# A change to a kernel

A Trainium2 kernel in Tile for eight cores. Each change is traced through the code before it is run; then its result is given, and at the end why.

## The inputs

From the reference program:

~~~python
D_MODEL = 1024
BATCH = 1
SEQ = 512
DEPTH = 2
N_MIXERS = 2
N_SGU_LAYERS = (DEPTH + 1) // 2
N_SWA_LAYERS = DEPTH // 2
CHUNK = 128
SGU_WIDTH = 2 * D_MODEL
SGU_GROUPS = 16
SGU_GROUP_DIM = SGU_WIDTH // SGU_GROUPS
HEAD_DIM = 64
N_HEADS = D_MODEL // HEAD_DIM
N_KV_HEADS = 4
KV_GROUP = N_HEADS // N_KV_HEADS
WINDOW = 128
BLOCK = WINDOW
REL_BUCKETS = 32
REL_MAX_DIST = 128
D_FF = 2816
CONV_WIDTH = 3
EPS = 1e-6
kernel_name = "hybrid_sgu_swa_convffn"
_drawn_inputs = setup_float32
def setup_float32(seed: int = 0) -> dict:
    key = jax.random.key(0)
    ks = jax.random.split(key, 20)
    f32 = jnp.float32
    nrm = lambda k, shape, scale: jax.random.normal(k, shape, f32) * scale
    return {
        "x": nrm(ks[0], (BATCH, SEQ, D_MODEL), 1.0),
        "mix_norm": 1.0 + nrm(ks[1], (DEPTH, D_MODEL), 0.05),
        "ffn_norm": 1.0 + nrm(ks[2], (DEPTH, D_MODEL), 0.05),
        "sgu_w_in": nrm(ks[3], (N_SGU_LAYERS, D_MODEL, 2 * SGU_WIDTH), D_MODEL ** -0.5),
        "sgu_v_gain": 1.0 + nrm(ks[4], (N_SGU_LAYERS, SGU_WIDTH), 0.05),
        "sgu_w_s": nrm(ks[5], (N_SGU_LAYERS, SGU_GROUPS, CHUNK, CHUNK), CHUNK ** -0.5),
        "sgu_b_s": 1.0 + nrm(ks[6], (N_SGU_LAYERS, SGU_GROUPS, CHUNK), 0.05),
        "sgu_w_out": nrm(ks[7], (N_SGU_LAYERS, SGU_WIDTH, D_MODEL), SGU_WIDTH ** -0.5),
        "attn_w_qkv": nrm(ks[8], (N_SWA_LAYERS, D_MODEL, (N_HEADS + 2 * N_KV_HEADS) * HEAD_DIM), D_MODEL ** -0.5),
        "attn_q_gain": 1.0 + nrm(ks[9], (N_SWA_LAYERS, HEAD_DIM), 0.05),
        "attn_k_gain": 1.0 + nrm(ks[10], (N_SWA_LAYERS, HEAD_DIM), 0.05),
        "attn_sinks": nrm(ks[11], (N_SWA_LAYERS, N_HEADS), 0.5),
        "attn_w_o": nrm(ks[12], (N_SWA_LAYERS, N_HEADS * HEAD_DIM, D_MODEL), (N_HEADS * HEAD_DIM) ** -0.5),
        "rel_bias": nrm(ks[13], (REL_BUCKETS, N_HEADS), 0.5),
        "ffn_w_up": nrm(ks[14], (DEPTH, D_MODEL, 2 * D_FF), D_MODEL ** -0.5),
        "ffn_conv_w": nrm(ks[15], (DEPTH, CONV_WIDTH, 2 * D_FF), CONV_WIDTH ** -0.5),
        "ffn_conv_b": nrm(ks[16], (DEPTH, 2 * D_FF), 0.02),
        "ffn_w_down": nrm(ks[17], (DEPTH, D_FF, D_MODEL), D_FF ** -0.5),
    }
def setup_float32(seed=0):
    import zlib
    import numpy as np
    out = dict(_drawn_inputs(seed))
    spreads = {}
    factors = {'sgu_v_gain': 2.731,
     'attn_q_gain': 8.0,
     'attn_k_gain': 8.0,
     'attn_sinks': 64.0,
     'ffn_conv_b': 3.251}
    for name, (base, spread) in spreads.items():
        noise = np.random.default_rng([zlib.crc32(name.encode()), seed]).standard_normal(out[name].shape)
        drawn = base * np.exp(spread * noise) if base else spread * noise
        out[name] = __import__('jax').numpy.asarray(drawn.astype(out[name].dtype))
    for name, factor in factors.items():
        out[name] = (out[name] * factor).astype(out[name].dtype)
    return out
def setup_inputs():
    return {k: jnp.asarray(v).astype(jnp.bfloat16) for k, v in setup_float32(0).items()}
~~~

## The kernel

This version passes the check below. Parts that the changes do not touch are left out, as marked.

~~~python
import math
import numpy as np
import ml_dtypes
import concourse.bass as bass
from concourse import mybir
BF = mybir.dt.bfloat16
F32 = mybir.dt.float32
HF = mybir.dt.float16
ACT = mybir.ActivationFunctionType
ALU = mybir.AluOpType
AXX = mybir.AxisListType.X
G8 = [list(range(8))]
ALL = ("core_a", "core_b", "hbm")
NQ = 4
EPS = 1e-6
NOSYNC = mybir.DependencyInfo(mybir.DependencyClass.NoSync, mybir.DependencyReason.DATA)
FS = 352
BIAS = 2.0
NEG = -1e30
def input_shard_spec():
    return {
        "sgu_v_gain": (None, ALL),
        "sgu_w_s": (None, ALL, None, None),
        "sgu_b_s": (None, ALL, None),
        "sgu_w_out": (None, ALL, None),
        "attn_sinks": (None, ALL),
        "attn_w_o": (None, ALL, None),
        "rel_bias": (None, ALL),
        "ffn_w_down": (None, ALL, None),
    }
def _consts():
    bf = ml_dtypes.bfloat16
    ident = np.eye(128, dtype=bf)
    sel = np.zeros((128, 16), bf)
    for p in range(128):
        sel[p, p % 16] = 1
    mask = np.triu(np.ones((128, 128))).astype(bf)
    ones = np.full((128, 128), 1.0 / 1024, bf)
    blk = np.zeros((128, 128), bf)
    blk[:64, :64] = 1.0 / 64
    blk[64:, 64:] = 1.0 / 64
    return ident, np.concatenate([sel, ident, mask, ones, blk], axis=1)
def _onehot():
# ... lines 44 to 48 left out
    bucket = np.where(n < max_exact, n, large).astype(np.int32)
    oh = np.zeros((33, 384), ml_dtypes.bfloat16)
    for col in range(384):
        d = 255 - col
        if 0 <= d < 128:
            oh[bucket[d], col] = 1
        else:
            oh[32, col] = 1
    return oh
class Sched:
    def __init__(self, rot, make, loose):
        self.loose, self.bias = loose, 0.0
        self.ops, self.rot, self.make, self.T = [], rot, make, {}
        self.writers, self.readers, self.users, self.ready = {}, {}, {}, {}
    def op(self, eng, dur, fn, r=(), w=(), lat=0.08):
        i = len(self.ops)
        deps = set()
        for k in r:
            for k2, l in self.writers.get(k[:2], {}).items():
                if len(k) == 2 or k2 == k or len(k2) == 2:
                    deps.update(l)
        for k in w:
            for k2, l in self.readers.get(k[:2], {}).items():
                if len(k) == 2 or k2 == k or len(k2) == 2:
                    deps.update(l)
        tiles = set()
        for k in list(r) + list(w):
            if k[0] in self.rot:
                tiles.add(k[:2])
                self.users.setdefault(k[:2], []).append(i)
        for k in r:
            self.readers.setdefault(k[:2], {}).setdefault(k, []).append(i)
        for k in w:
            self.writers.setdefault(k[:2], {}).setdefault(k, []).append(i)
        deps.discard(i)
        t0 = max([self.ready.get(k[0], 0.0) for k in r], default=0.0)
        self.ops.append(dict(eng=eng, dur=dur, fn=fn, deps=deps, tiles=tiles, t0=t0, lat=lat, bias=self.bias))
        return i
    def run(self):
        ops, n = self.ops, len(self.ops)
        succ = [[] for _ in ops]
        for i, o in enumerate(ops):
            for d in o["deps"]:
                succ[d].append(i)
        cp = [0.0] * n
        for i in range(n - 1, -1, -1):
            o = ops[i]
            cp[i] = o["dur"] + max([cp[j] + o["lat"] for j in succ[i]], default=0.0)
        fin, free = {}, {}
        left = {k: len(u) for k, u in self.users.items()}
        kfin, held = {}, {}
        self.slots = {t: [(0.0, j) for j in range(v[0])] for t, v in self.rot.items()}
        self.nalloc = dict.fromkeys(self.rot, 0)
        self.prog = {t: [k for k in self.users if k[0] == t] for t in self.rot}
        self.tiles = {}
        ndep = [len(o["deps"]) for o in ops]
        cand = [i for i in range(n) if ndep[i] == 0]
        while cand:
            best = None
            for i in cand:
                o = ops[i]
                t = max([o["t0"], free.get(o["eng"], 0.0)] + [fin[d] + (ops[d]["lat"] if ops[d]["eng"] != o["eng"] else 0.02)
                                                             for d in o["deps"]])
                ok = True
                for k in o["tiles"]:
# ... lines 114 to 116 left out
                    if tag not in self.loose and self.prog[tag][self.nalloc[tag]] != k:
                        ok = False
                        break
                    slot = min(self.slots[tag], default=None)
                    if slot is None:
                        ok = False
                        break
                    t = max(t, slot[0])
                if not ok:
                    continue
# ... lines 127 to 129 left out
            assert best is not None, [(ops[i]["eng"], ops[i]["tiles"]) for i in cand][:20]
# ... lines 131 to 133 left out
            for k in sorted(o["tiles"]):
                if k not in self.T:
                    self.nalloc[k[0]] += 1
                    slot = min(self.slots[k[0]])
                    self.slots[k[0]].remove(slot)
                    held[k] = slot[1]
                    if (k[0], slot[1]) not in self.tiles:
                        self.tiles[k[0], slot[1]] = self.make(k[0], slot[1])
                    self.T[k] = self.tiles[k[0], slot[1]]
            fin[i] = t + o["dur"]
            free[o["eng"]] = fin[i]
            for k in o["tiles"]:
                left[k] -= self.users[k].count(i)
                kfin[k] = max(kfin.get(k, 0.0), fin[i])
                if left[k] == 0:
                    self.slots[k[0]].append((kfin[k] + 0.08, held[k]))
            if o["fn"]:
                o["fn"]()
            for j in succ[i]:
                ndep[j] -= 1
                if ndep[j] == 0:
                    cand.append(j)
        print("model end", max(fin.values()))
def kernel(tc, ins, outs):
    nc = tc.nc
    x = ins["x"][0]
    out = outs[0][0]
    pid = nc.sync.partition_id()
    ident_np, consts_np = _consts()
    ident_d = nc.inline_tensor(ident_np, name="ident_c")
    consts_d = nc.inline_tensor(consts_np, name="consts_c")
    oh_d = nc.inline_tensor(_onehot(), name="onehot_c")
    with (
        tc.sbuf_pool(name="wp", bufs=1) as wp,
# ... lines 168 to 170 left out
        tc.tile_pool(name="dr", bufs=1, space=bass.MemoryType.DRAM) as dr,
    ):
        dma = nc.sync.dma_start
        xt = [wp.tile([128, 1024], BF, name=f"xt{q}") for q in range(NQ)]
        cst = wp.tile([128, 16 + 512], BF, name="cst")
        selr = wp.tile([128, 16], BF, name="selr")
        stg = wp.tile([34, 128], BF, name="stg")
        w_vu = wp.tile([128, 16, 256], BF, name="w_vu")
        w_v, w_u = w_vu[:, 0:8, :], w_vu[:, 8:16, :]
        wins = ins["sgu_w_in"][0].rearrange("(c p) f -> p c f", p=128)
        dma(out=xt[0][:], in_=x[0:128, :])
        dma(out=cst[:], in_=consts_d[:, :])
        dma(out=stg[0:16, :], in_=ins["mix_norm"].rearrange("l (c p) -> (l c) p", p=128))
        dma(out=stg[16:32, :], in_=ins["ffn_norm"].rearrange("l (c p) -> (l c) p", p=128))
        dma(out=stg[32:34, :], in_=ins["sgu_v_gain"][0].rearrange("(c p) -> c p", p=128))
        dma(out=w_v, in_=wins[:, :, bass.ds(pid * 256 + 2048, 256)])
        cstg = wp.tile([16, FS], BF, name="cstg")
        def load_conv(l):
            for hf in range(2):
                dma(out=cstg[l * 8 + hf * 4:l * 8 + hf * 4 + 3, :],
                    in_=ins["ffn_conv_w"][l][:, bass.ds(pid * FS + hf * 2816, FS)])
                dma(out=cstg[l * 8 + hf * 4 + 3:l * 8 + hf * 4 + 4, :],
                    in_=ins["ffn_conv_b"][l:l + 1, bass.ds(pid * FS + hf * 2816, FS)])
        load_conv(0)
        load_conv(1)
        dma(out=xt[1][:], in_=x[128:256, :])
        ws = wp.tile([128, 2, 128], BF, name="ws")
        dma(out=ws[:], in_=ins["sgu_w_s"][0].rearrange("g t s -> t g s"))
        bsb = wp.tile([128, 2, 128], BF, name="bsb")
        dma(out=bsb[:], in_=ins["sgu_b_s"][0].partition_broadcast(128))
        dma(out=w_u, in_=wins[:, :, bass.ds(pid * 256, 256)])
        dma(out=xt[2][:], in_=x[256:384, :])
        dma(out=xt[3][:], in_=x[384:512, :])
        dma(out=selr[:], in_=ident_d[:, bass.ds(pid * 16, 16)])
        w_so = wp.tile([128, 2, 1024], BF, name="w_so")
        dma(out=w_so[:], in_=ins["sgu_w_out"][0].rearrange("(k p) f -> p k f", p=128))
        w_up, w_dn = [], []
        wu_v = ins["ffn_w_up"].rearrange("l (c p) f -> l p c f", p=128)
        def load_ffn(l):
            t = wp.tile([128, 8, 736], BF, name=f"w_up{l}")
            nc.gpsimd.memset(t[:, :, 704:736], 0.0)
            for hf in range(2):
                dma(out=t[:, :, hf * FS:(hf + 1) * FS],
                    in_=wu_v[l][:, :, bass.ds(pid * FS + hf * 2816, FS)])
            w_up.append(t)
            if l == 0:
                d = wp.tile([128, 3, 1024], BF, name=f"w_dn{l}")
            else:
                d = w_vu[:].rearrange("p a b -> p (a b)")[:, 0:3072].rearrange("p (k f) -> p k f", k=3)
            w_dn.append(d)
            if l == 0:
                load_dn(l)
        def load_dn(l):
            wd, d = ins["ffn_w_down"][l], w_dn[l]
            dma(out=d[:, 0:2, :], in_=wd[0:256, :].rearrange("(k p) f -> p k f", p=128))
            dma(out=d[0:96, 2, :], in_=wd[256:352, :])
        load_ffn(0)
        w_q = wp.tile([128, 8, 128], BF, name="w_q")
        w_k = wp.tile([128, 8, 128], BF, name="w_k")
        wqkv = ins["attn_w_qkv"][0].rearrange("(c p) f -> p c f", p=128)
        kvid = nc.sync.snap(pid // 2)
        dma(out=w_q[:], in_=wqkv[:, :, bass.ds(pid * 128, 128)])
        dma(out=w_k[:, :, 0:64], in_=wqkv[:, :, bass.ds(kvid * 64 + 1024, 64)])
        dma(out=w_k[:, :, 64:128], in_=wqkv[:, :, bass.ds(kvid * 64 + 1280, 64)])
        w_o = wp.tile([128, 1024], BF, name="w_o")
        dma(out=w_o[:], in_=ins["attn_w_o"][0])
        sinks_b = wp.tile([128, 2], BF, name="sinks_b")
        dma(out=sinks_b[:], in_=ins["attn_sinks"][0].partition_broadcast(128))
        relb = wp.tile([32, 2], BF, name="relb")
        dma(out=relb[:], in_=ins["rel_bias"][:, :])
        oh = wp.tile([33, 384], BF, name="oh")
        dma(out=oh[:], in_=oh_d[:, :])
        qkg = wp.tile([128, 2], BF, name="qkg")
        for hf in range(2):
            dma(out=qkg[hf * 64:(hf + 1) * 64, 0:1], in_=ins["attn_q_gain"][0].unsqueeze(1))
            dma(out=qkg[hf * 64:(hf + 1) * 64, 1:2], in_=ins["attn_k_gain"][0].unsqueeze(1))
        load_ffn(1)
        epst = wp.tile([128, 1], F32, name="epst")
        nc.gpsimd.memset(epst[:], EPS)
        mhalf = wp.tile([128, 1], F32, name="mhalf")
        nc.gpsimd.memset(mhalf[:], -0.5)
        sel = cst[:, 0:16]
        ident = cst[:, 16:144]
        tmask = cst[:, 144:272]
        ones = cst[:, 272:400]
        blk = cst[:, 400:528]
        ident16 = wp.tile([128, 128], HF, name="ident16")
        nc.vector.tensor_copy(out=ident16[:], in_=ident)
        gT = wp.tile([128, 34], F32, name="gT")
        wsT = wp.tile([128, 2, 128], BF, name="wsT")
        cw = wp.tile([128, 3, 16], F32, name="cw")
        nc.gpsimd.memset(cw[:], 0.0)
        cwm = {(l, k): wp.tile([128, 6, 128], HF, name=f"cwm{l}_{k}") for l in range(2) for k in range(4)}
        sinks = wp.tile([128, 2], F32, name="sinks")
        qkgf = wp.tile([128, 2], F32, name="qkgf")
        bias_t = wp.tile([128, 2, 256], BF, name="bias_t")
        relx = wp.tile([33, 2, 128], BF, name="relx")
        nc.gpsimd.memset(relx[:], NEG)
        gs = wp.tile([128, 2, 384], BF, name="gs")
        gd = dr.tile([2, 128 * 384], BF, name="gd")
        kT = wp.tile([128, NQ, 128], HF, name="kT")
        def buf(name, shape, dt=HF):
            return [wp.tile(shape, dt, name=f"{name}{q}") for q in range(NQ)]
# ... lines 274 to 278 left out
        R = [buf(f"R{s}_", [128, 1024]) for s in range(4)]
        A = [buf(f"A{s}_", [128, 8, 8, 16]) for s in range(3)]
        Of = buf("Of", [128, 8, 128], BF)
        shared = [t[:] for t in sqr + Of + [b for l in R + A for b in l]]
        junk_a = wp.tile([128, 1024], BF, name="junk_a")
        junk_d = wp.tile([128, 512], BF, name="junk_d")
        rot = {
# ... lines 286 to 289 left out
            "sq": (2, [128, 8, 16], HF, wk), "hg": (2, [128, 8, 16], F32, wk), "rs": (2, [128, 16], F32, wk),
            "hn": (2, [128, 8, 16], HF, wk), "a": (3, [128, 6, 130], HF, wk), "cv": (2, [128, 6, 128], HF, wk),
            "t0": (2, [128, 3, 128], HF, wk), "t1": (2, [128, 3, 128], HF, wk), "eg": (2, [128, 3, 128], F32, wk),
            "sg": (2, [128, 3, 128], HF, wk), "g": (2, [128, 3, 128], HF, wk),
            "vT": (2, [128, 128], HF, wk), "sqq": (2, [128, 256], HF, wk), "rsq": (2, [128, 256], F32, wk),
            "qn": (3, [128, 128], HF, wk), "tmp": (2, [128, 2, 256], F32, wk), "sx": (4, [128, 12], F32, wk),
            "pr": (2, [128, 2, 256], HF, wk), "dg": (2, [128, 2, 128], HF, wk), "pTs": (2, [128, 2, 256], HF, wk),
            "oT": (2, [128, 128], HF, wk), "y": (2, [128, 8, 16], BF, wk), "of": (2, [128, 128], BF, wk),
        }
        def make(tag, j):
            n, shape, dt, pool = rot[tag]
            return pool.tile(shape, dt, name=f"r_{tag}{j}")
        S = Sched(rot, make, ("bk",))
        T = S.T
        op = S.op
        S.ready.update(x0=2.6, x1=5.0, x2=7.2, x3=8.0, cst=3.0, stg=3.0, w_v=4.5, ws=5.5, bsb=5.5, w_u=6.5, w_so=10.0,
                       w_up0=13.0, w_dn0=15.0, cstg=3.0, w_q=17.0, w_k=17.5, w_o=18.0, small=19.0, w_up1=22.0,
                       selr=8.5)
        mm, act, V, G = nc.tensor.matmul, nc.scalar.activation, nc.vector, nc.gpsimd
        COL = 0.00052
        def PE(cols, fn, r, w, **k):
            op("PE", cols * COL, fn, r, w, **k)
        def AC(el, fn, r, w, extra=0.0, **k):
            op("ACT", 0.2 + el / 1400 + extra, fn, r, w, **k)
        def DV(el, fn, r, w, f=1.0, n=1, **k):
            op("DVE", n * 0.08 + el / 960 / f, fn, r, w, **k)
        def PL(el, fn, r, w, **k):
            op("POOL", 0.12 + el / 500, fn, r, w, **k)
        lnexp = []
        gelus = []
        def after(i):
            tc.add_manual_dep(i.ins, lnexp[0].ins.name, NOSYNC, reason="table")
        def exchange(kind, cc, dst, src, dk, sk, tx=0.73):
            def fn():
                s = next(sem_i)
                if kind == "a2a":
                    d, sr = dst[:], T[src][:]
                    inc = cc.remote_dma_broadcast_einops(d, sr, remote_sem=s, rearrange="R (S p) f -> S (R p) f")
                elif kind == "sq":
                    d = dst[:]
                    inc = cc.remote_dma_broadcast_einops(d, T[src][:, 2:3], remote_sem=s, repeat="R p f -> S p (R f)")
                elif kind == "of":
                    d = dst[:]
                    inc = cc.remote_dma_broadcast_einops(d, T[src][:], remote_sem=s, repeat="R (c t) f -> S (R t) c f", sizes=dict(c=8))
                else:
                    d = dst[:].rearrange("p r c t -> p r (c t)")
                    inc = cc.remote_dma_broadcast_einops(d, T[src][:].rearrange("p c t -> p (c t)"), remote_sem=s,
                                                         repeat="R p f -> S p R f")
                cc.wait_inc(s, inc, acquire=[d])
            op("POOL", 0.06, fn, [sk], [("X",) + dk], lat=0.3)
            op("XD", tx, None, [("X",) + dk, sk], [dk], lat=0.7)
        def prologue():
            pk = ("bk", "gT")
            PE(34, lambda: mm(T[pk][:, 0:34], lhsT=stg[:], rhs=ident[0:34, 0:34], start=True, stop=True),
               [("stg",), ("cst",)], [pk])
            DV(34, lambda: V.tensor_copy(out=gT[:], in_=T[pk][:, 0:34]), [pk], [("gT",)])
        def prep_sgu():
            pk = ("bk", "wsT")
            def f():
                for g in range(2):
                    mm(T[pk][:, g * 128:(g + 1) * 128], lhsT=ws[:, g, :], rhs=ident, start=True, stop=True)
            PE(256, f, [("ws",), ("cst",)], [pk])
            DV(256, lambda: V.tensor_tensor(out=wsT[:], in0=T[pk][:, 0:256].rearrange("p (g t) -> p g t", g=2),
                                            in1=tmask.unsqueeze(1).to_broadcast([128, 2, 128]), op=ALU.mult), [pk], [("wsT",)])
        def prep_conv():
            pk = ("bk", "cw")
            def f():
                for m in range(3):
                    mw = 128 if m < 2 else 96
                    mm(T[pk][0:mw, m * 16:(m + 1) * 16], lhsT=cstg[:, m * 128:m * 128 + mw],
                       rhs=ident[0:16, 0:16], start=True, stop=True)
            PE(48, f, [("cstg",), ("cst",)], [pk])
            DV(32, lambda: V.tensor_copy(out=cw[:, 0:2, :], in_=T[pk][:, 0:32].rearrange("p (m r) -> p m r", m=2)), [pk], [("cw", 0, 0)])
            DV(16, lambda: V.tensor_copy(out=cw[0:96, 2, :], in_=T[pk][0:96, 32:48]), [pk], [("cw", 0, 1)])
            cwv = cw[:].rearrange("p m (l h k) -> p l k h m", l=2, h=2)
            for l in range(2):
                for h in range(2):
                    for k in (0, 2, 1, 3):
                        PL(384, lambda l=l, k=k, h=h: G.tensor_copy(
                            out=cwm[l, k][:, 3 * h:3 * h + 3, :],
                            in_=cwv[:, l, k, h].unsqueeze(2).to_broadcast([128, 3, 128])), [("cw", 0)], [("cwm", l, (k, h))])
        def prep_attn():
            def f1():
                V.tensor_copy(out=sinks[:], in_=sinks_b[:])
                V.tensor_scalar(out=qkgf[:, 0:1], in0=qkg[:, 0:1], scalar1=0.125, scalar2=None, op0=ALU.mult)
                V.tensor_copy(out=qkgf[:, 1:2], in_=qkg[:, 1:2])
            DV(4, f1, [("small",)], [("sinks",)], n=3)
            DV(256, lambda: V.tensor_copy(out=relx[0:32, :, :], in_=relb[:].unsqueeze(2).to_broadcast([32, 2, 128])), [("small",)], [("relx",)])
            for h in range(2):
                pk = ("bk", "relx%d" % h)
                PE(384, lambda h=h, pk=pk: mm(T[pk][:, 0:384], lhsT=relx[:, h, :], rhs=oh[:], start=True, stop=True), [("relx",), ("small",)], [pk])
                DV(384, lambda h=h, pk=pk: V.tensor_copy(out=gs[:, h, :], in_=T[pk][:, 0:384]), [pk], [("gs", h)])
                op("SP", 0.1, lambda h=h: dma(out=gd[h].rearrange("(p f) -> p f", p=128), in_=gs[:, h, :]), [("gs", h)], [("gd", h)], lat=2.5)
                def f2(h=h):
                    base = gd[h, 127:128]
                    dma(out=bias_t[:, h, :], in_=bass.AP(base.tensor, base.offset, [[383, 128], [1, 256]]))
                op("SP", 0.1, f2, [("gd", h)], [("bias", h)], lat=2.5)
        def s1(q):
            ss, dk, hk = ("ss", q), ("dgx", q), ("h0", q)
            xk = (f"x{q}",)
            if q == 0:
                AC(512, lambda: act(out=junk_a[:, 0:512], in_=xt[q][:, 0:512], func=ACT.Square, scale=1.0 / 32, accum_out=T[ss][:, 0:1]),
                   [xk], [ss + (0,)])
                DV(512, lambda: V.tensor_tensor_reduce(out=junk_d[:], in0=xt[q][:, 512:1024], in1=xt[q][:, 512:1024], scale=1.0 / 1024,
                                                       scalar=EPS, op0=ALU.mult, op1=ALU.add, accum_out=T[ss][:, 1:2]),
                   [xk], [ss + (1,)])
            else:
                AC(1024, lambda: act(out=junk_a[:], in_=xt[q][:], func=ACT.Square, scale=1.0 / 32, accum_out=T[ss][:, 0:1]), [xk], [ss + (0,)])
            PL(0, lambda: G.tensor_tensor(out=T[ss][:, 2:3], in0=T[ss][:, 0:1], in1=epst[:] if q else T[ss][:, 1:2], op=ALU.add), [ss], [ss + (2,)])
            op("POOL", 0.5, lambda: G.tensor_tensor(out=T[ss][:, 3:4], in0=T[ss][:, 2:3], in1=mhalf[:], op=ALU.pow), [ss + (2,)], [ss + (3,)])
            DV(128, lambda: V.tensor_scalar(out=T[dk][:], in0=ident, scalar1=T[ss][:, 3:4], scalar2=None, op0=ALU.mult),
               [ss + (3,), ("cst",)], [dk], f=2)
            for hf in range(2):
                pk = ("bk", ("x", q, hf))
                def f(hf=hf, pk=pk):
                    for c in range(4):
                        cc_ = hf * 4 + c
                        mm(T[pk][:, c * 128:(c + 1) * 128], lhsT=xt[q][:, cc_ * 128:(cc_ + 1) * 128], rhs=T[dk][:], start=True, stop=True)
                PE(512, f, [dk, xk], [pk])
                DV(512, lambda hf=hf, pk=pk: V.tensor_tensor(
                    out=T[hk][:, hf * 4:hf * 4 + 4, :], in0=T[pk][:].rearrange("p (c t) -> p c t", c=4),
                    in1=gT[:, hf * 4:hf * 4 + 4].unsqueeze(2).to_broadcast([128, 4, 128]), op=ALU.mult), [pk, ("gT",)], [hk + (hf,)])
            vk = ("bk", ("v", q))
            def fv(hf):
                for c in range(hf * 4, hf * 4 + 4):
                    mm(T[vk][:, 0:256], lhsT=T[hk][:, c, :], rhs=w_v[:, c, :], start=(c == 0), stop=(c == 7))
            PE(1024, lambda: fv(0), [hk + (0,), ("w_v",)], [vk + (0,)])
            PE(1024, lambda: fv(1), [hk + (1,), ("w_v",), vk + (0,)], [vk + (1,)])
            sv = ("sv", q)
            def fg():
                gelus.append(act(out=vsb[q][:], in_=T[vk][:, 0:256], func=ACT.Gelu))
            AC(256, fg, [vk], [("v", q), ("gelu", 0, q)])
            AC(256, lambda: act(out=junk_a[:, 0:256], in_=vsb[q][:], func=ACT.Square, accum_out=T[sv][:, 2:3]), [("v", q)], [sv + (2,)])
            exchange("sq", cc, sqr[q], sv, ("sqr", q), sv + (2,), tx=0.05)
        def s2(q):
            hk, uk = ("h0", q), ("bk", ("u", q))
            def f(m):
                for c in range(8):
                    mm(T[uk][:, m * 128:(m + 1) * 128], lhsT=w_u[:, c, m * 128:(m + 1) * 128], rhs=T[hk][:, c, :],
                       start=(c == 0), stop=(c == 7))
            for m in range(2):
                PE(1024, lambda m=m: f(m), [hk, ("w_u",)], [uk + (m,)])
            def fg():
                gelus.append(act(out=usb[q][:], in_=T[uk][:, 0:256].rearrange("p (m t) -> p m t", m=2), func=ACT.Gelu))
            AC(256, fg, [uk], [("u", q), ("gelu", 1, q)])
        def table():
            def f():
                lnexp.append(nc.scalar.preload_act_table_set("natural_log_exp_and_others"))
                for i in gelus:
                    tc.add_manual_dep(lnexp[0].ins, i.ins.name, NOSYNC, reason="table")
            op("ACT", 1.3, f, [("gelu", 0), ("gelu", 1)], [("table",)])
        def evac(name, pks, R_, q, dk):
            t = ("partf" if name[0] == "f" else "parts", name)
            AC(512, lambda: act(out=T[t][:, 0:512], in_=T[pks[0]][:], func=ACT.Copy), [pks[0]], [t + (0,)])
            DV(512, lambda: V.tensor_copy(out=T[t][:, 512:1024], in_=T[pks[1]][:]), [pks[1]], [t + (1,)])
            exchange("a2a", cc, R_[q], t, dk, t)
        def s3(q):
            sv, vn, pk, st, ak = ("sv", (q, 1)), ("vn", q), ("bk", ("s", q)), ("s_t", q), ("act", q)
            DV(8, lambda: V.tensor_reduce(out=T[sv][:, 0:1], in_=sqr[q][:], axis=AXX, op=ALU.add), [("sqr", q)], [sv + (0,)])
            DV(1, lambda: V.tensor_scalar(out=T[sv][:, 1:2], in0=T[sv][:, 0:1], scalar1=1.0 / 2048, scalar2=EPS, op0=ALU.mult, op1=ALU.add),
               [sv + (0,)], [sv + (1,)])
            op("POOL", 0.5, lambda: G.tensor_tensor(out=T[sv][:, 3:4], in0=T[sv][:, 1:2], in1=mhalf[:], op=ALU.pow), [sv + (1,)], [sv + (3,)])
            DV(256, lambda: V.tensor_scalar(out=T[vn][:], in0=vsb[q][:], scalar1=T[sv][:, 3:4], scalar2=None, op0=ALU.mult),
               [sv + (3,), ("v", q)], [vn], f=2)
            def f():
                for g in range(2):
                    mm(T[pk][:, g * 128:(g + 1) * 128], lhsT=T[vn][:, g * 128:(g + 1) * 128], rhs=wsT[:, g, :], start=True, stop=True)
# ... lines 457 to 463 left out
                def f(n=n):
                    for k in range(2):
                        mm(T[pks[n]][:], lhsT=T[ak][:, k, :], rhs=w_so[:, k, n * 512:(n + 1) * 512], start=(k == 0), stop=(k == 1))
                PE(1024, f, [ak, ("w_so",)], [pks[n]])
            evac(("s", q), pks, R[0], q, ("R0", q))
        def rn(s, q, gcol):
            pk = ("sm", (s, q))
            h = hs[s][q]
            sq, hg, rs, hn = ("sq", (s, q)), ("hg", (s, q)), ("rs", (s, q)), ("hn", (s, q))
            def f():
                ph = T[pk][:, 0:128].rearrange("p (c t) -> p c t", c=8)
                for c in range(8):
                    mm(ph[:, c, :], lhsT=R[s][q][:, c * 128:(c + 1) * 128], rhs=sel, start=True, stop=(s > 0))
                    if s == 0:
                        mm(ph[:, c, :], lhsT=xt[q][:, c * 128:(c + 1) * 128], rhs=selr[:], start=False, stop=True)
            PE(200, f, [(f"R{s}", q)] + ([("selr",)] if s == 0 else []), [pk])
            pv = lambda: T[pk][:, 0:128].rearrange("p (c t) -> p c t", c=8)
            if s == 0:
                DV(128, lambda: V.tensor_copy(out=h[:], in_=pv()), [pk], [("h", s, q)])
            else:
                DV(128, lambda: V.tensor_tensor(out=h[:], in0=pv(), in1=hs[s - 1][q][:], op=ALU.add), [pk, ("h", s - 1, q)], [("h", s, q)])
            AC(128, lambda: act(out=T[sq][:], in_=h[:], func=ACT.Square), [("h", s, q)], [sq])
            PL(128, lambda: G.tensor_tensor(out=T[hg][:], in0=h[:], in1=gT[:, gcol:gcol + 8].unsqueeze(2).to_broadcast([128, 8, 16]), op=ALU.mult),
               [("h", s, q), ("gT",)], [hg])
            def f2():
                for c in range(8):
                    mm(T[pk][:, 128:144], lhsT=ones, rhs=T[sq][:, c, :], start=(c == 0), stop=(c == 7))
            PE(200, f2, [sq], [pk + (1,)])
            AC(16, lambda: after(act(out=T[rs][:], in_=T[pk][:, 128:144], func=ACT.Ln, bias=epst[:])), [pk + (1,), ("table",)], [rs])
            AC(16, lambda: act(out=T[rs][:], in_=T[rs][:], func=ACT.Exp, scale=-0.5), [rs], [rs])
            DV(128, lambda: V.tensor_tensor(out=T[hn][:], in0=T[hg][:], in1=T[rs][:].unsqueeze(1).to_broadcast([128, 8, 16]), op=ALU.mult),
               [hg, rs], [hn])
            exchange("ag", cc, A[s][q], hn, (f"A{s}", q), hn)
# ... lines 497 to 501 left out
                    def f(m=m, hf=hf, pk=pk):
                        m0 = hf * FS + m * 128
                        for c in range(8):
                            mm(T[pk][:, m * 128:(m + 1) * 128], lhsT=w_up[l][:, c, m0:m0 + 128], rhs=A[s][q][:, :, c, :],
                               start=(c == 0), stop=(c == 7))
# ... lines 507 to 535 left out
                def f(n=n):
                    for k in range(3):
                        kp = 128 if k < 2 else 96
                        mm(T[pks[n]][:], lhsT=T[gk][0:kp, k, :], rhs=w_dn[l][0:kp, k, n * 512:(n + 1) * 512], start=(k == 0), stop=(k == 2))
# ... lines 540 to 545 left out
                def f(m=m, w=w):
                    for c in range(8):
                        mm(T[pq][:, m * 128:(m + 1) * 128], lhsT=w[:, c, :], rhs=a[:, :, c, :], start=(c == 0), stop=(c == 7))
# ... lines 549 to 568 left out
                def f(h=h, hp=hp, pS=pS):
                    kr = kT[hp, max(q - 1, 0):q + 1, :].rearrange("p b t -> p (b t)")
                    mm(T[pS][:, k0:256], lhsT=T[qn][hp, :], rhs=kr, start=True, stop=True)
# ... lines 572 to 588 left out
            def f():
                for kb in kbs:
                    for h in range(2):
                        mm(T[pT][:, kb * 256 + h * 128:kb * 256 + (h + 1) * 128], lhsT=T[pr][:, h, kb * 128:(kb + 1) * 128],
                           rhs=T[dg][:, h, :], start=True, stop=True)
# ... lines 594 to 596 left out
            def f():
                for i, kb in enumerate(kbs):
                    mm(T[pO][:, 0:256], lhsT=vd[q - 1 + kb][:].rearrange("p a d -> p (a d)"), rhs=T[pTs][:, kb, :],
                       start=(i == 0), stop=(i == len(kbs) - 1))
# ... lines 601 to 607 left out
        def final(q):
            pk, y, of = ("sm", ("F", q)), ("y", q), ("of", q)
            def f():
                for c in range(8):
                    mm(T[pk][:, c * 16:c * 16 + 16], lhsT=R[3][q][:, c * 128:(c + 1) * 128], rhs=sel, start=True, stop=True)
            PE(200, f, [("R3", q)], [pk])
            DV(128, lambda: V.tensor_tensor(out=T[y][:], in0=T[pk][:, 0:128].rearrange("p (c t) -> p c t", c=8), in1=hs[2][q][:], op=ALU.add),
               [pk, ("h", 2, q)], [y])
            PE(128, lambda: mm(T[pk][:, 128:256], lhsT=T[y][:].rearrange("p c t -> p (c t)"), rhs=ident, start=True, stop=True), [y], [pk + (1,)])
            DV(128, lambda: V.tensor_copy(out=T[of][:], in_=T[pk][:, 128:256]), [pk + (1,)], [of])
            exchange("of", cc, Of[q], of, ("Of", q), of)
            op("SP", 0.4, lambda: dma(out=out[q * 128:(q + 1) * 128, :], in_=Of[q][:].rearrange("p c f -> p (c f)")), [("Of", q)], [("out", q)], lat=2)
        nc.scalar.preload_act_table_set("gelu_and_others")
        with tc.collective(replica_groups=G8, shared_outs=shared, sems=9 * NQ) as cc:
            sem_i = iter(cc.sems)
            prologue()
            def quarters(*fs):
                for q in range(NQ):
                    S.bias = -BIAS * q
                    for f in fs:
                        f(q)
                S.bias = 0.0
            quarters(s1, s2)
            op("SP", 0.8, lambda: load_dn(1), [("gelu", 0), ("gelu", 1)], [("w_dn1",)], lat=8.0)
            prep_sgu()
            prep_conv()
            table()
            quarters(s3)
            quarters(lambda q: rn(0, q, 16))
            quarters(lambda q: ffn(0, q, 0), lambda q: rn(1, q, 8))
            prep_attn()
            quarters(attn, lambda q: rn(2, q, 24))
            quarters(lambda q: ffn(1, q, 2), final)
            ET = mybir.EngineType
            with tc.manual_schedule(engines={ET.PE, ET.Activation, ET.DVE, ET.Pool}):
                S.run()
~~~

## The check

Each version is built for the chip and then run in the instruction-level simulator with its race detector on. The run must end, and the outputs must be finite and agree with the reference within bounds. A version can fail by a data race, a semaphore race, a deadlock, NaN or inf, wrong values, a read of memory that it has not written, or a refusal by the build. The simulator fills memory that was never written with NaN and refuses most reads of bytes that still belong to an earlier tile. Tile gives a tile its slot at its first write; tiles of one tag take their slots in the order in which the code first writes them, while other ready work may be reordered; a deadlock over slots is found when the kernel is built.

## Change 1, to the kernel above

~~~diff
--- before.py
+++ after.py
@@ -15,7 +15,7 @@
 EPS = 1e-6
 NOSYNC = mybir.DependencyInfo(mybir.DependencyClass.NoSync, mybir.DependencyReason.DATA)
 FS = 352
-BIAS = 2.0
+BIAS = 3.0
 NEG = -1e30
 def input_shard_spec():
     return {
@@ -55,6 +55,10 @@
         else:
             oh[32, col] = 1
     return oh
+LAT = {("ACT", "ACT"): 0.15, ("ACT", "DVE"): 0.142, ("ACT", "PE"): 0.17, ("ACT", "POOL"): 0.18, ("DVE", "ACT"): 0.128,
+       ("DVE", "DVE"): 0.127, ("DVE", "PE"): 0.15, ("DVE", "POOL"): 0.155, ("PE", "ACT"): 0.197, ("PE", "DVE"): 0.197,
+       ("PE", "PE"): 0.02, ("POOL", "DVE"): 0.12, ("POOL", "ACT"): 0.12, ("POOL", "POOL"): 0.106, ("POOL", "PE"): 0.15,
+       ("SP", "SP"): 0.0}
 class Sched:
     def __init__(self, rot, make, loose):
         self.loose, self.bias = loose, 0.0
@@ -93,7 +97,7 @@
         cp = [0.0] * n
         for i in range(n - 1, -1, -1):
             o = ops[i]
-            cp[i] = o["dur"] + max([cp[j] + o["lat"] for j in succ[i]], default=0.0)
+            cp[i] = o["dur"] + max([cp[j] + LAT.get((o["eng"], ops[j]["eng"]), o["lat"]) for j in succ[i]], default=0.0)
         fin, free = {}, {}
         left = {k: len(u) for k, u in self.users.items()}
         kfin, held = {}, {}
@@ -107,7 +111,7 @@
             best = None
             for i in cand:
                 o = ops[i]
-                t = max([o["t0"], free.get(o["eng"], 0.0)] + [fin[d] + (ops[d]["lat"] if ops[d]["eng"] != o["eng"] else 0.02)
+                t = max([o["t0"], free.get(o["eng"], 0.0)] + [fin[d] + LAT.get((ops[d]["eng"], o["eng"]), ops[d]["lat"])
                                                              for d in o["deps"]])
                 ok = True
                 for k in o["tiles"]:
@@ -146,7 +150,7 @@
                 left[k] -= self.users[k].count(i)
                 kfin[k] = max(kfin.get(k, 0.0), fin[i])
                 if left[k] == 0:
-                    self.slots[k[0]].append((kfin[k] + 0.08, held[k]))
+                    self.slots[k[0]].append((kfin[k] + 0.16, held[k]))
             if o["fn"]:
                 o["fn"]()
             for j in succ[i]:
@@ -158,7 +162,6 @@
     nc = tc.nc
     x = ins["x"][0]
     out = outs[0][0]
-    pid = nc.sync.partition_id()
     ident_np, consts_np = _consts()
     ident_d = nc.inline_tensor(ident_np, name="ident_c")
     consts_d = nc.inline_tensor(consts_np, name="consts_c")
@@ -177,74 +180,22 @@
         stg = wp.tile([34, 128], BF, name="stg")
         w_vu = wp.tile([128, 16, 256], BF, name="w_vu")
         w_v, w_u = w_vu[:, 0:8, :], w_vu[:, 8:16, :]
-        wins = ins["sgu_w_in"][0].rearrange("(c p) f -> p c f", p=128)
-        dma(out=xt[0][:], in_=x[0:128, :])
-        dma(out=cst[:], in_=consts_d[:, :])
-        dma(out=stg[0:16, :], in_=ins["mix_norm"].rearrange("l (c p) -> (l c) p", p=128))
-        dma(out=stg[16:32, :], in_=ins["ffn_norm"].rearrange("l (c p) -> (l c) p", p=128))
-        dma(out=stg[32:34, :], in_=ins["sgu_v_gain"][0].rearrange("(c p) -> c p", p=128))
-        dma(out=w_v, in_=wins[:, :, bass.ds(pid * 256 + 2048, 256)])
         cstg = wp.tile([16, FS], BF, name="cstg")
-        def load_conv(l):
-            for hf in range(2):
-                dma(out=cstg[l * 8 + hf * 4:l * 8 + hf * 4 + 3, :],
-                    in_=ins["ffn_conv_w"][l][:, bass.ds(pid * FS + hf * 2816, FS)])
-                dma(out=cstg[l * 8 + hf * 4 + 3:l * 8 + hf * 4 + 4, :],
-                    in_=ins["ffn_conv_b"][l:l + 1, bass.ds(pid * FS + hf * 2816, FS)])
-        load_conv(0)
-        load_conv(1)
-        dma(out=xt[1][:], in_=x[128:256, :])
         ws = wp.tile([128, 2, 128], BF, name="ws")
-        dma(out=ws[:], in_=ins["sgu_w_s"][0].rearrange("g t s -> t g s"))
         bsb = wp.tile([128, 2, 128], BF, name="bsb")
-        dma(out=bsb[:], in_=ins["sgu_b_s"][0].partition_broadcast(128))
-        dma(out=w_u, in_=wins[:, :, bass.ds(pid * 256, 256)])
-        dma(out=xt[2][:], in_=x[256:384, :])
-        dma(out=xt[3][:], in_=x[384:512, :])
-        dma(out=selr[:], in_=ident_d[:, bass.ds(pid * 16, 16)])
         w_so = wp.tile([128, 2, 1024], BF, name="w_so")
-        dma(out=w_so[:], in_=ins["sgu_w_out"][0].rearrange("(k p) f -> p k f", p=128))
-        w_up, w_dn = [], []
-        wu_v = ins["ffn_w_up"].rearrange("l (c p) f -> l p c f", p=128)
-        def load_ffn(l):
-            t = wp.tile([128, 8, 736], BF, name=f"w_up{l}")
-            nc.gpsimd.memset(t[:, :, 704:736], 0.0)
-            for hf in range(2):
-                dma(out=t[:, :, hf * FS:(hf + 1) * FS],
-                    in_=wu_v[l][:, :, bass.ds(pid * FS + hf * 2816, FS)])
-            w_up.append(t)
-            if l == 0:
-                d = wp.tile([128, 3, 1024], BF, name=f"w_dn{l}")
-            else:
-                d = w_vu[:].rearrange("p a b -> p (a b)")[:, 0:3072].rearrange("p (k f) -> p k f", k=3)
-            w_dn.append(d)
-            if l == 0:
-                load_dn(l)
-        def load_dn(l):
-            wd, d = ins["ffn_w_down"][l], w_dn[l]
-            dma(out=d[:, 0:2, :], in_=wd[0:256, :].rearrange("(k p) f -> p k f", p=128))
-            dma(out=d[0:96, 2, :], in_=wd[256:352, :])
-        load_ffn(0)
+        w_up = [wp.tile([128, 8, 736], BF, name=f"w_up{l}") for l in range(2)]
+        for l in range(2):
+            nc.gpsimd.memset(w_up[l][:, :, 704:736], 0.0)
+        w_dn = [wp.tile([128, 3, 1024], BF, name="w_dn0"),
+                w_vu[:].rearrange("p a b -> p (a b)")[:, 0:3072].rearrange("p (k f) -> p k f", k=3)]
         w_q = wp.tile([128, 8, 128], BF, name="w_q")
         w_k = wp.tile([128, 8, 128], BF, name="w_k")
-        wqkv = ins["attn_w_qkv"][0].rearrange("(c p) f -> p c f", p=128)
-        kvid = nc.sync.snap(pid // 2)
-        dma(out=w_q[:], in_=wqkv[:, :, bass.ds(pid * 128, 128)])
-        dma(out=w_k[:, :, 0:64], in_=wqkv[:, :, bass.ds(kvid * 64 + 1024, 64)])
-        dma(out=w_k[:, :, 64:128], in_=wqkv[:, :, bass.ds(kvid * 64 + 1280, 64)])
         w_o = wp.tile([128, 1024], BF, name="w_o")
-        dma(out=w_o[:], in_=ins["attn_w_o"][0])
         sinks_b = wp.tile([128, 2], BF, name="sinks_b")
-        dma(out=sinks_b[:], in_=ins["attn_sinks"][0].partition_broadcast(128))
         relb = wp.tile([32, 2], BF, name="relb")
-        dma(out=relb[:], in_=ins["rel_bias"][:, :])
         oh = wp.tile([33, 384], BF, name="oh")
-        dma(out=oh[:], in_=oh_d[:, :])
         qkg = wp.tile([128, 2], BF, name="qkg")
-        for hf in range(2):
-            dma(out=qkg[hf * 64:(hf + 1) * 64, 0:1], in_=ins["attn_q_gain"][0].unsqueeze(1))
-            dma(out=qkg[hf * 64:(hf + 1) * 64, 1:2], in_=ins["attn_k_gain"][0].unsqueeze(1))
-        load_ffn(1)
         epst = wp.tile([128, 1], F32, name="epst")
         nc.gpsimd.memset(epst[:], EPS)
         mhalf = wp.tile([128, 1], F32, name="mhalf")
@@ -302,23 +253,88 @@
         S = Sched(rot, make, ("bk",))
         T = S.T
         op = S.op
-        S.ready.update(x0=2.6, x1=5.0, x2=7.2, x3=8.0, cst=3.0, stg=3.0, w_v=4.5, ws=5.5, bsb=5.5, w_u=6.5, w_so=10.0,
-                       w_up0=13.0, w_dn0=15.0, cstg=3.0, w_q=17.0, w_k=17.5, w_o=18.0, small=19.0, w_up1=22.0,
-                       selr=8.5)
         mm, act, V, G = nc.tensor.matmul, nc.scalar.activation, nc.vector, nc.gpsimd
         COL = 0.00052
         def PE(cols, fn, r, w, **k):
             op("PE", cols * COL, fn, r, w, **k)
         def AC(el, fn, r, w, extra=0.0, **k):
-            op("ACT", 0.2 + el / 1400 + extra, fn, r, w, **k)
+            op("ACT", 0.06 + el / 1230 + extra, fn, r, w, **k)
         def DV(el, fn, r, w, f=1.0, n=1, **k):
-            op("DVE", n * 0.08 + el / 960 / f, fn, r, w, **k)
-        def PL(el, fn, r, w, **k):
-            op("POOL", 0.12 + el / 500, fn, r, w, **k)
+            op("DVE", n * 0.067 + el / 960 / f, fn, r, w, **k)
+        def PL(el, fn, r, w, rate=500, **k):
+            op("POOL", 0.1 + el / rate, fn, r, w, **k)
+        def load(key, us, fn, eng="SP", r=()):
+            op(eng, 0.38, fn, r, [("L",) + key], lat=0.65)
+            op("XD", us, None, [("L",) + key], [key], lat=0.9)
+        ld, ac = nc.sync.dma_start, nc.scalar.dma_start
+        wins = ins["sgu_w_in"][0].rearrange("(c p) f -> p c f", p=128)
+        wu_v = ins["ffn_w_up"].rearrange("l (c p) f -> l p c f", p=128)
+        wqkv = ins["attn_w_qkv"][0].rearrange("(c p) f -> p c f", p=128)
+        reg = {}
+        def load_x(q):
+            load(("x", q), 0.76, lambda: ld(out=xt[q][:], in_=x[q * 128:(q + 1) * 128, :]))
+        def load_pid():
+            def f():
+                reg["pid"] = nc.sync.partition_id()
+            op("SP", 0.95, f, [], [("pid",)])
+        def load_conv():
+            w, bb = ins["ffn_conv_w"], ins["ffn_conv_b"]
+            for h in range(2):
+                for l in range(2):
+                    load(("cstg", l, h), 0.01, lambda l=l, h=h: ld(out=cstg[l * 8 + h * 4:l * 8 + h * 4 + 3, :],
+                                                             in_=w[l][:, bass.ds(reg["pid"] * FS + h * 2816, FS)]), r=[("pid",)])
+                    load(("cstg", l + 2, h), 0.01, lambda l=l, h=h: ld(out=cstg[l * 8 + h * 4 + 3:l * 8 + h * 4 + 4, :],
+                                                                 in_=bb[l:l + 1, bass.ds(reg["pid"] * FS + h * 2816, FS)]), r=[("pid",)])
+        def load_up(l, r=()):
+            for h in range(2):
+                load((f"w_up{l}", h), 2.19, lambda h=h: ld(out=w_up[l][:, :, h * FS:(h + 1) * FS],
+                                                           in_=wu_v[l][:, :, bass.ds(reg["pid"] * FS + h * 2816, FS)]), r=[("pid",)] + list(r))
+        def load_dn(l, r=()):
+            wd, d = ins["ffn_w_down"][l], w_dn[l]
+            load((f"w_dn{l}", 0), 1.56, lambda: ld(out=d[:, 0:2, :], in_=wd[0:256, :].rearrange("(k p) f -> p k f", p=128)), r=r)
+            load((f"w_dn{l}", 1), 0.6, lambda: ld(out=d[0:96, 2, :], in_=wd[256:352, :]), r=r)
+        def loads0():
+            load_x(0)
+            load(("cst",), 0.41, lambda: ac(out=cst[:], in_=consts_d[:, :]), "ACT")
+            load(("stg", 0), 0.02, lambda: ac(out=stg[0:16, :], in_=ins["mix_norm"].rearrange("l (c p) -> (l c) p", p=128)), "ACT")
+            load(("stg", 1), 0.02, lambda: ac(out=stg[16:32, :], in_=ins["ffn_norm"].rearrange("l (c p) -> (l c) p", p=128)), "ACT")
+            load(("stg", 2), 0.01, lambda: ac(out=stg[32:34, :], in_=ins["sgu_v_gain"][0].rearrange("(c p) -> c p", p=128)), "ACT")
+            load_pid()
+            load(("w_v",), 1.56, lambda: ld(out=w_v, in_=wins[:, :, bass.ds(reg["pid"] * 256 + 2048, 256)]), r=[("pid",)])
+            load_x(1)
+            load(("w_u",), 1.56, lambda: ld(out=w_u, in_=wins[:, :, bass.ds(reg["pid"] * 256, 256)]), r=[("pid",)])
+            load(("ws",), 0.36, lambda: ld(out=ws[:], in_=ins["sgu_w_s"][0].rearrange("g t s -> t g s")))
+            load(("bsb",), 0.18, lambda: ld(out=bsb[:], in_=ins["sgu_b_s"][0].partition_broadcast(128)))
+            load_x(2)
+            load_x(3)
+            load_conv()
+            load(("w_so",), 1.56, lambda: ld(out=w_so[:], in_=ins["sgu_w_out"][0].rearrange("(k p) f -> p k f", p=128)))
+            load(("selr",), 0.06, lambda: ld(out=selr[:], in_=ident_d[:, bass.ds(reg["pid"] * 16, 16)]), r=[("pid",)])
+            load_up(0)
+            load_dn(0)
+        def loads1():
+            r = [("R0", 1)]
+            pid = lambda: reg["pid"]
+            def f():
+                reg["kv"] = nc.sync.snap(pid() // 2)
+                ld(out=w_k[:, :, 0:64], in_=wqkv[:, :, bass.ds(reg["kv"] * 64 + 1024, 64)])
+            load(("w_k", 0), 0.73, f, r=r + [("pid",)])
+            load(("w_k", 1), 0.73, lambda: ld(out=w_k[:, :, 64:128], in_=wqkv[:, :, bass.ds(reg["kv"] * 64 + 1280, 64)]), r=[("L", "w_k", 0)])
+            load(("w_q",), 1.46, lambda: ld(out=w_q[:], in_=wqkv[:, :, bass.ds(pid() * 128, 128)]), r=r + [("pid",)])
+            load(("small", 1), 0.01, lambda: ld(out=relb[:], in_=ins["rel_bias"][:, :]), r=r)
+            load(("small", 2), 0.03, lambda: ld(out=oh[:], in_=oh_d[:, :]), r=r)
+            load(("small", 3), 0.01, lambda: ld(out=sinks_b[:], in_=ins["attn_sinks"][0].partition_broadcast(128)), r=r)
+            for hf in range(2):
+                load(("small", 4 + hf), 0.01, lambda hf=hf: ld(out=qkg[hf * 64:(hf + 1) * 64, 0:1], in_=ins["attn_q_gain"][0].unsqueeze(1)), r=r)
+                load(("small", 6 + hf), 0.01, lambda hf=hf: ld(out=qkg[hf * 64:(hf + 1) * 64, 1:2], in_=ins["attn_k_gain"][0].unsqueeze(1)), r=r)
+            load(("w_o",), 0.76, lambda: ld(out=w_o[:], in_=ins["attn_w_o"][0]), r=r)
+        def loads2():
+            load_up(1, [("R1", 0)])
+            load_dn(1, [("gelu", 0), ("gelu", 1), ("R1", 0)])
         lnexp = []
         gelus = []
         def after(i):
-            tc.add_manual_dep(i.ins, lnexp[0].ins.name, NOSYNC, reason="table")
+            assert lnexp
         def exchange(kind, cc, dst, src, dk, sk, tx=0.73):
             def fn():
                 s = next(sem_i)
@@ -336,8 +352,8 @@
                     inc = cc.remote_dma_broadcast_einops(d, T[src][:].rearrange("p c t -> p (c t)"), remote_sem=s,
                                                          repeat="R p f -> S p R f")
                 cc.wait_inc(s, inc, acquire=[d])
-            op("POOL", 0.06, fn, [sk], [("X",) + dk], lat=0.3)
-            op("XD", tx, None, [("X",) + dk, sk], [dk], lat=0.7)
+            op("POOL", 0.06, fn, [sk], [("X",) + dk], lat=0.36)
+            op("XD", tx, None, [("X",) + dk, sk], [dk], lat=0.3)
         def prologue():
             pk = ("bk", "gT")
             PE(34, lambda: mm(T[pk][:, 0:34], lhsT=stg[:], rhs=ident[0:34, 0:34], start=True, stop=True),
@@ -365,9 +381,9 @@
             for l in range(2):
                 for h in range(2):
                     for k in (0, 2, 1, 3):
-                        PL(384, lambda l=l, k=k, h=h: G.tensor_copy(
+                        PL(384, rate=1100, fn=lambda l=l, k=k, h=h: G.tensor_copy(
                             out=cwm[l, k][:, 3 * h:3 * h + 3, :],
-                            in_=cwv[:, l, k, h].unsqueeze(2).to_broadcast([128, 3, 128])), [("cw", 0)], [("cwm", l, (k, h))])
+                            in_=cwv[:, l, k, h].unsqueeze(2).to_broadcast([128, 3, 128])), r=[("cw", 0)], w=[("cwm", l, (k, h))])
         def prep_attn():
             def f1():
                 V.tensor_copy(out=sinks[:], in_=sinks_b[:])
@@ -386,7 +402,7 @@
                 op("SP", 0.1, f2, [("gd", h)], [("bias", h)], lat=2.5)
         def s1(q):
             ss, dk, hk = ("ss", q), ("dgx", q), ("h0", q)
-            xk = (f"x{q}",)
+            xk = ("x", q)
             if q == 0:
                 AC(512, lambda: act(out=junk_a[:, 0:512], in_=xt[q][:, 0:512], func=ACT.Square, scale=1.0 / 32, accum_out=T[ss][:, 0:1]),
                    [xk], [ss + (0,)])
@@ -435,8 +451,6 @@
         def table():
             def f():
                 lnexp.append(nc.scalar.preload_act_table_set("natural_log_exp_and_others"))
-                for i in gelus:
-                    tc.add_manual_dep(lnexp[0].ins, i.ins.name, NOSYNC, reason="table")
             op("ACT", 1.3, f, [("gelu", 0), ("gelu", 1)], [("table",)])
         def evac(name, pks, R_, q, dk):
             t = ("partf" if name[0] == "f" else "parts", name)
@@ -620,6 +634,7 @@
         nc.scalar.preload_act_table_set("gelu_and_others")
         with tc.collective(replica_groups=G8, shared_outs=shared, sems=9 * NQ) as cc:
             sem_i = iter(cc.sems)
+            loads0()
             prologue()
             def quarters(*fs):
                 for q in range(NQ):
@@ -628,16 +643,17 @@
                         f(q)
                 S.bias = 0.0
             quarters(s1, s2)
-            op("SP", 0.8, lambda: load_dn(1), [("gelu", 0), ("gelu", 1)], [("w_dn1",)], lat=8.0)
             prep_sgu()
             prep_conv()
             table()
             quarters(s3)
             quarters(lambda q: rn(0, q, 16))
             quarters(lambda q: ffn(0, q, 0), lambda q: rn(1, q, 8))
+            loads1()
+            loads2()
             prep_attn()
             quarters(attn, lambda q: rn(2, q, 24))
             quarters(lambda q: ffn(1, q, 2), final)
             ET = mybir.EngineType
-            with tc.manual_schedule(engines={ET.PE, ET.Activation, ET.DVE, ET.Pool}):
+            with tc.manual_schedule(engines={ET.PE, ET.Activation, ET.DVE, ET.Pool, ET.SP}):
                 S.run()
~~~

### Trace

1. The diff, in order.
 - `BIAS` goes from 2.0 to 3.0. A `LAT` table feeds the critical path and the start-time model in `run`, and a released slot's model delay goes from 0.08 to 0.16.
 - `pid` and every `dma(...)` load at the top of `kernel` are removed. This covers x, cst, stg, w_v, cstg, ws, bsb, w_u, selr, w_so, w_up, w_dn, w_q, w_k, w_o, sinks_b, relb, oh and qkg. The tiles and the w_up tail memsets stay.
 - `S.ready.update(...)` is removed and the engine costs change.
 - `load` and `loads0/1/2` add scheduler ops that issue those DMAs, on SP or ACT, under keys such as `("stg", 0)`, `("cstg", l, h)`, `("small", 1)` and `("w_up0", h)`.
 - `after` and `table` lose their manual dependencies. Exchange latencies change.
 - The cwm copies get keyword arguments. `xk` becomes `("x", q)`.
 - `loads0()` is called before `prologue()`, and `loads1()`, `loads2()` before `prep_attn()`. The old `op("SP", ... load_dn(1) ...)` is removed.
 - SP joins the `manual_schedule` engines.

2. Constants, `LAT` and the slot delay. They alter only the numbers by which the model picks the next op and the slot (`t`, `cp`, the bias), hence the order in which `o["fn"]()` is called and which slot a tile takes. The selection lines of `run` are partly left out. Semaphores come from the order in which instructions are traced, so a new order is harmless as long as each writer is traced before its reader. Everything below tests that condition.

3. Registers. `load_pid` writes key `("pid",)`, and the loads that use `reg["pid"]` read `("pid",)`. In `op`, `self.writers.get(k[:2])` looks up `("pid",)`, the same tuple that was stored, so the edge exists. `reg["kv"]` is set in the `("w_k", 0)` load, and the second load reads `("L", "w_k", 0)`, which that op writes. Both registers are set before use.

4. x tiles. `load_x(q)` writes `("x", q)` through the XD op, and `s1` reads `xk = ("x", q)`; the tuples are equal. The intermediate `("L", "x", q)` has `k[:2]` = `("L", "x")`, and the filter `k2 == k` picks the right q. `rn(0, q)` reads `xt[q]` but names only R0 and selr; R0 follows s3 and s1 of that quarter, so x has been loaded. These edges hold.

5. Reads left outside `S.run()`. The old `dma(out=cst[:], in_=consts_d[:, :])` stood near the top. Unchanged code after the tiles still does:
 - `ident = cst[:, 16:144]`
 - `ident16 = wp.tile([128, 128], HF, name="ident16")`
 - `nc.vector.tensor_copy(out=ident16[:], in_=ident)`
 
 Question: who writes `cst` before this copy? The only writer now is `ac(out=cst[:], in_=consts_d[:, :])`, a lambda handed to `load` in `loads0`. `loads0()` itself is called inside `tc.collective`, and the lambda runs only when `S.run()` reaches `if o["fn"]: o["fn"]()`. That is the last statement of the kernel, long after the copy has been traced.
 
 So at the copy, bytes 32 to 287 of each of the 128 rows of `cst` have no earlier write. Dependencies are taken in traced order, so the later DMA is at most made to wait for the copy (write after read), never the reverse. `cst` has no slot or data at that point. This is a read of never-written memory on every schedule, and no printed line closes it. No printed line uses `ident16`, but the read itself is printed.

6. One-element keys against longer ones. `prologue` reads `("stg",)`; the loads write `("stg", 0)`, `("stg", 1)`, `("stg", 2)`. Writers are stored under `k[:2]`, that is `("stg", 0)` and so on, while the read looks up `("stg",)[:2]` = `("stg",)`. The dictionary returns nothing, and the wildcard test `len(k) == 2` is never reached. The scheduler has no edge from these loads. The prologue matmul does have an edge from `("cst",)`, whose modelled arrival is about 0.38 + 0.65 + 0.41 + 0.9 = 2.3 at the earliest. The three stg loads on ACT could be issued by about 1.5. They may therefore be traced first by luck of the model, after which real tracking would add the wait. This place is not certain to fail.

7. `cstg`, same mismatch. `prep_conv` reads `("cstg",)` and `("cst",)`; the loads write `("cstg", l, h)`, stored as `("cstg", l)` for l = 0 to 3. No edge. The eight loads sit on SP behind pid (0.95) and others at 0.38 each, and with no successor but their XD op their `cp` is tiny. The matmul can start in the model once cst arrives, at about 2.3 to 3.1. By then SP has had room for about four to six further 0.38 issues after pid and x0, with higher-`cp` work such as w_v competing. The matmul is likely traced before all of `cstg` is written.

8. `small`. `prep_attn` reads `("small",)` for `sinks_b`, `qkg` and `relb`; the loads write `("small", 1)` to `("small", 7)` and wait for `("R0", 1)`, which lies after s1 and s3. The first DVE op of `prep_attn` has no dependencies at all and its `t0` is 0.0, since `ready` is now empty. It is a candidate from the first pass, with DVE free at 0, while `sinks_b` can be loaded only after a whole exchange. Its critical path also runs through attention, whereas the loads have almost none. So `V.tensor_copy(out=sinks[:], in_=sinks_b[:])` is very probably traced before its load: a second read of unwritten bytes. The exact choice rule is in left-out lines of `run`.

9. w_up, w_dn. The loads write `("w_up0", 0)`, `("w_up0", 1)` and the like. The reads in `ffn` are left out and are not guessed at. `load_dn(1)` overwrites `w_vu`; it reads both gelu keys and `("R1", 0)`, and real tracking covers the write after the w_v and w_u matmuls if those are traced first, which the gelu edges give.

10. Activation tables. The `table` op still depends on `("gelu", 0)` and `("gelu", 1)`, which match the three-element gelu writes, and the Ln op reads `("table",)`. ACT is under the manual schedule. The Trainium skill (ScalarE: Activation LUTs) says a missing function gives wrong values without a fault, yet here the order edges remain.

11. Legality. DMAs move to the SP and ACT queues, both hardware descriptor generation, with BF data on both sides and no cast. No new tile is allocated, so space does not grow.

12. Weighing. The certain fault is the `ident16` copy of step 5, traced before any write of `cst`, whatever order `S.run()` picks. The reads of `sinks_b`, `relb` and `cstg` are further probable ones of the same kind. NaN would follow from such a read, but the read itself is met first. A refusal by the builder is possible. The forecast is a read of never-written memory.

Verdict before the run: it reads memory that it has not written, or goes out of bounds (chance of passing: 4 in 100).

### Result

The version read memory that it had not written, or went out of bounds.

~~~text
concourse.bass_interp.WorkerFailure: Worker process crashed during simulation: 1 (exit code 1), 2 (exit code 1), 3 (exit code 1), 4 (exit code 1), 5 (exit code 1), 6 (exit code 1), 7 (exit code 1), 8 (exit code 1)
Worker 1 raised RuntimeError: Attempt to read data for sbuf tensor cst_112 (id: 10) accessed memory that's uninitialized
(The other workers' errors are in this exception's `raised`, and on stderr.)
~~~

## Trying a fix

Step 5 found it: `cst_112` in the message is `cst`, read by the `ident16` copy before the load handed over in `loads0` is run by `S.run()`. The copy must be traced after that load. Steps 6 to 8 name the sibling slip: one-element reads miss the writers of longer keys.

~~~diff
--- before.py
+++ after.py
@@ -69,7 +69,10 @@
         deps = set()
         for k in r:
-            for k2, l in self.writers.get(k[:2], {}).items():
-                if len(k) == 2 or k2 == k or len(k2) == 2:
-                    deps.update(l)
+            for p, ws in self.writers.items():
+                if p != k[:2] and p[:1] != k:
+                    continue
+                for k2, l in ws.items():
+                    if len(k) <= 2 or k2 == k or len(k2) == 2:
+                        deps.update(l)
         for k in w:
             for k2, l in self.readers.get(k[:2], {}).items():
@@ -207,5 +210,4 @@
         blk = cst[:, 400:528]
         ident16 = wp.tile([128, 128], HF, name="ident16")
-        nc.vector.tensor_copy(out=ident16[:], in_=ident)
         gT = wp.tile([128, 34], F32, name="gT")
         wsT = wp.tile([128, 2, 128], BF, name="wsT")
@@ -359,5 +361,8 @@
             PE(34, lambda: mm(T[pk][:, 0:34], lhsT=stg[:], rhs=ident[0:34, 0:34], start=True, stop=True),
                [("stg",), ("cst",)], [pk])
-            DV(34, lambda: V.tensor_copy(out=gT[:], in_=T[pk][:, 0:34]), [pk], [("gT",)])
+            def f():
+                V.tensor_copy(out=gT[:], in_=T[pk][:, 0:34])
+                V.tensor_copy(out=ident16[:], in_=ident)
+            DV(162, f, [pk, ("cst",)], [("gT",)], n=2)
         def prep_sgu():
             pk = ("bk", "wsT")
~~~

The copy now follows the `("cst",)` edge, and all quarter work follows `("gT",)`, so uses of `ident16` likely come later. One-element reads now wait for every part of `stg`, `cstg`, `small` and likely the FFN weights. No tile or semaphore is added, and every new edge points to an earlier op. What remains is the new order meeting slot limits in left-out lines, or register work on SP under the manual schedule; a pass is more likely. Chance of passing: 77 in 100.

The patched version passed the check.

The run confirms that the read of unwritten bytes is gone in the simulator; the patched version was not run on a chip. It cures the fault, but `("gT",)` readers now wait in the scheduler for the copy too. No run tested the key hunk alone. That "all quarter work follows `("gT",)`" is false: the `Square` in `s1` reads just `("x", q)`. The later uses of `ident16` were a guess at left-out lines.

## Why change 1 failed

The rule is from the code and the message: a read traced before its only writer sees unwritten bytes, and Tile can at most make that later write wait for the read. In the starting kernel `dma(out=cst[:], in_=consts_d[:, :])` stood above the copy in the trace, so Tile made the copy wait. No printed line reads `ident16`; on a chip the copy would have filled that tile with stale bytes.

The trace in hindsight. Step 5 decided it, with the right cause. Step 12's "NaN would follow" is not shown for this copy, since no printed line reads `ident16`.

Step 7's "about four to six further 0.38 issues" is false: x0 and pid end at 1.33, and by 2.34 to 3.1 there is room for about 2.7 to 4.7.

Step 2's condition, that each writer is traced before its reader, is too narrow: a reader must also be traced before a later overwrite of its bytes, as the matmuls on `w_v` and `w_u` must before `load_dn(1)`. Step 11's "DMAs move to the SP and ACT queues" is true only of the `cst` and `stg` loads, which move to ACT; the others were on SP already, through `dma = nc.sync.dma_start`.

The doubts in steps 6, 7 and 8 (`stg`, `cstg`, `small`) rest on a real key mismatch. The failing run stopped on `cst`, so their effect was not seen; step 8 leans on left-out lines of `run`. The patched version matches a one-element read with the longer keys of its writers, so it has these edges.

To carry over. When top-level loads are moved into deferred scheduler ops, look for every reader of those tiles still traced outside the scheduler, and check that each read's key is matched by the key the load writes.
